# A change to a kernel

A Trainium2 kernel in raw Bass. Each change is traced through the code before it is run; then its result is given, and at the end why.

## The inputs

From the reference program:

~~~python
D_MODEL = 1024
BATCH = 1
SEQ = 512
DEPTH = 1
GRID_W = 64
CTX_LEN = 256
MIX_WIDTH = D_MODEL
HG_WIDTH = MIX_WIDTH // 2
HG_HEADS = 4
HG_KDIM = 128
HG_KEYS = HG_HEADS * HG_KDIM
HG_VDIM = HG_WIDTH // HG_HEADS
SC_WIDTH = MIX_WIDTH - HG_WIDTH
CONV_W = 3
CHUNK = 32
N_EXPERTS = 16
EC_CAPACITY = 2
EXPERT_DFF = 2 * D_MODEL
N_MOD = 6
EPS = 1e-6
IN_COLS = 3 * HG_KEYS + 2 * HG_WIDTH + 3 * SC_WIDTH
D_MIX = D_MODEL
HEAD_DIM = 64
RWKV_HEADS = 6
D_RWKV = RWKV_HEADS * HEAD_DIM
DECAY_LORA = 64
AAA_LORA = 64
GATE_LORA = 128
RWKV_LNX_EPS = 64e-5
MOBA_HEADS = 6
D_MOBA = MOBA_HEADS * HEAD_DIM
MOBA_BLOCK = 256
MOBA_TOPK = 3
MOBA_QCHUNK = 32
GMLP_GROUPS = 4
D_GMLP = GMLP_GROUPS * HEAD_DIM
GMLP_CHUNK = 128
D_FF = ((8 * D_MODEL // 3 + 255) // 256) * 256
NORM_EPS = 1e-6
A_COLS = 3 * D_RWKV + DECAY_LORA + AAA_LORA + GATE_LORA
B_COLS = 3 * D_MOBA
C_COLS = 2 * D_GMLP
D_IN = A_COLS + B_COLS + C_COLS
_first_inputs = second_inputs
_narrow_inputs = second_inputs
def setup_inputs(seed=0):
    out = dict(first_inputs(seed))
    for name, value in second_inputs(seed + 1).items():
        if name != "x":
            out[name + "_2"] = value
    for name, value in third_inputs(seed + 2).items():
        if name != "x":
            out[name + "_3"] = value
    return out
def setup_inputs(seed=0):
    import zlib
    import numpy as np
    out = dict(_drawn_inputs(seed))
    spreads = {}
    factors = {}
    for name, (base, spread) in spreads.items():
        noise = np.random.default_rng([zlib.crc32(name.encode()), seed]).standard_normal(out[name].shape)
        drawn = base * np.exp(spread * noise) if base else spread * noise
        out[name] = jnp.asarray(drawn.astype(out[name].dtype))
    for name, factor in factors.items():
        out[name] = (out[name] * factor).astype(out[name].dtype)
    return out
~~~

## The kernel

This version passes the check below. Parts that the changes do not touch are left out, as marked.

~~~python
from contextlib import ExitStack
import numpy as np
import concourse.bass as bass
from concourse import mybir
F32 = mybir.dt.float32
U32 = mybir.dt.uint32
I32 = mybir.dt.int32
ALU = mybir.AluOpType
ACT = mybir.ActivationFunctionType
AX = mybir.AxisListType
P = 128
D = 1024
T = 512
TC = 256
KD = D // P
# ... lines 16 to 20 left out
EXPERTS = 16
# ... lines 22 to 26 left out
NFF2 = 22
HEADS3 = 8
TAPS3 = 31
NFF3 = 32
INV_LEVELS = 7
WT = 32
RING = 3
EXP_CHUNKS = 3 * D * DFF1 // (P * P * WT)
PRODUCTS = [
# ... lines 36 to 57 left out
CHUNK0, BANK0 = {}, {}
_c = _b = 0
for _name, _f, _k, _banks in PRODUCTS:
    CHUNK0[_name], BANK0[_name] = _c, _b
# ... lines 62 to 65 left out
VECTORS = [
# ... lines 67 to 71 left out
    ("mix_pre3", 8), ("q_norm", 3), ("kv_norm", 2), ("conv3", 248), ("conv_b", 8), ("ln3_g", 8),
    ("ln3_b", 8), ("b_pw2", 8), ("mix_post3", 8), ("mlp_pre3", 8), ("mlp_post3", 8),
]
CONSTANTS = [
# ... lines 76 to 82 stand in the diff
    for name, n in parts:
        out[name] = (at, n)
        at += n
# ... lines 86 to 88 left out
class Semaphores:
# ... lines 90 to 95 left out
    def next(self, reader, name, step=1):
        self.seen[reader, name] = self.seen.get((reader, name), 0) + step
        return self.seen[reader, name]
def three_blocks(nc, x_in, ctx_in, vec_in, const_in, levels_in, pos_in, w_in, out):
    with ExitStack() as stack:
        S = Semaphores(nc, stack)
        sb = lambda name, shape, dt=F32: stack.enter_context(nc.sbuf_tensor(name, shape, dt))
        ring = sb("ring", [P, RING, WT, P])
        X = sb("X", [P, KD, T])
        H = sb("H", [P, KD, T])
        A = sb("A", [P, ARENA, T])
        vec = sb("vec", [P, NV])
        con = sb("con", [P, NC])
        small = sb("small", [P, 512])
        PS = stack.enter_context(nc.psum_tensor("PS", [P, 8, T], F32))
        def vcol(name, j, n=1):
            return vec[:, VOFF[name][0] + j:VOFF[name][0] + j + n]
        def ccol(name, j=0, n=1):
# ... lines 114 to 123 stand in the diff
        SMX = small[:, 192:204].rearrange("p (a t) -> p a t", t=TT)
        AFF = small[:, 256:320].rearrange("p (t e) -> p t e", e=EXPERTS)
        ICOL, GCOL = small[:, 204:212], small[:, 212:220]
        SLOT = small[:, 204:220].rearrange("p (c j) -> p c j", c=2)
        TOPV, TOPI = small[0:16, 320:384], small[0:16, 384:448]
        TOPU = small[:, 448:512].bitcast(U32)[0:16, :]
        def drained(eng, name, f):
            g = BANK0[name] + f
            eng.wait_ge(S[f"drained{g % 4}"], g // 4 + 1)
        def all_drained(eng, name, banks):
            for f in range(max(0, banks - 4), banks):
                drained(eng, name, f)
        def product_ready(eng, name, f):
            g = BANK0[name] + f
            eng.wait_ge(S["product"], g + 1)
            return PS[:, g % 4, :], S[f"drained{g % 4}"]
        def open_bank(name, f):
            g = BANK0[name] + f
            if g >= 4:
                nc.tensor.wait_ge(S[f"drained{g % 4}"], bank_uses(name, f))
            return PS[:, g % 4, :]
        def bank_uses(name, f):
            return (BANK0[name] + f) // 4
        def weight_tile(name, n, wide=1):
            g = CHUNK0[name] + n // WT
            if n % WT == 0:
                nc.tensor.wait_ge(S[f"loaded{g % RING}"], 16 * (g // RING + 1))
            v = ring[:, g % RING, n % WT:n % WT + wide, :]
            return v.rearrange("p a b -> p (a b)") if wide > 1 else v[:, 0, :]
        def products(name, fs, k_tiles, moving, out_width=T, tile0=0):
            begun = False
            for f in fs:
                bank = open_bank(name, f)
                for k in range(k_tiles):
                    n = tile0 + (f - fs[0]) * k_tiles + k
                    mm = nc.tensor.matmul(bank[:, 0:out_width], weight_tile(name, n), moving(k),
                                          start=k == 0, stop=k == k_tiles - 1)
                    begun = begun or n % WT == 0
                    if begun and k < k_tiles - 1:
# ... lines 163 to 177 stand in the diff
                            mm = nc.tensor.matmul(PS[:, b, :], ring[:, g % RING, j * k_tiles + k, :], moving(k),
                                                  start=k == 0, stop=k == k_tiles - 1)
# ... lines 180 to 195 stand in the diff
        def norm_squares(act, src, sq, n):
            for k in range(n):
                nc.scalar.activation(sq(k), src(k), ACT.Square).then_inc(S["squared"], 1)
        def norm_sum(pe, sq, n, bank, stat=None):
            for k in range(n):
                pe.wait_ge(S["squared"], S.next("pe", "squared"))
                mm = nc.tensor.matmul(bank, ones if stat is None else stat, sq(k), start=k == 0, stop=k == n - 1)
            mm.then_inc(S["summed"], 1)
        def norm_power(act, bank, r, width, eps_col=None, scale=None):
            act.wait_ge(S["summed"], S.next("act", "summed"))
            link(act, "act", nc.scalar.activation(r, bank, ACT.Ln, bias=eps if eps_col is None else eps_col,
                                                  scale=1.0 / width))
            nc.scalar.activation(r, r, ACT.Exp, scale=-0.5).then_inc(S["rstd"], 1)
        a = lambda n: A[:, n, :]
        Q, GB, ZF, I1, G1, GC, V1 = 0, 4, 8, 16, 20, 24, 28
        CZ = A[:, 32:38, :].rearrange("p a t -> p (a t)")
# ... lines 212 to 224 left out
        def first_sync(sp):
            sp.dma_start(vec[:, :], vec_in).then_inc(S["inputs"], 16)
            sp.dma_start(con[:, :], const_in).then_inc(S["inputs"], 16)
            sp.dma_start(X[:, :, :], x_in).then_inc(S["inputs"], 16)
            sp.dma_start(CX, ctx_in).then_inc(S["inputs"], 16)
            for g in range(RING):
                sp.dma_start(ring[:, g, :, :], w_in[g].rearrange("p (a b) -> p a b", b=P)).then_inc(S[f"loaded{g}"], 16)
# ... lines 232 to 250 left out
        def first_tensor(pe):
# ... lines 252 to 320 left out
            pe.wait_ge(S["h_ready"], S.next("pe", "h_ready"))
# ... lines 322 to 326 left out
            for k in range(8):
                bank = open_bank("tok1", k)
                for tt in range(TT):
                    mm = nc.tensor.transpose(bank[:, tt * P:(tt + 1) * P], H[:, k, tt * P:(tt + 1) * P], ident)
                    if k == tt == 0:
                        mm.then_inc(S["chunk_used"], 1)
                mm.then_inc(S["product"], 1)
# ... lines 334 to 339 left out
            nc.tensor.transpose(PS[0:CAP, 7, 64:64 + EXPERTS], TOPV, ident[0:EXPERTS, 0:EXPERTS]).then_inc(S["top_t"], 1)
# ... lines 341 to 344 left out
            all_drained(pe, "tok1", 8)
            pe.wait_ge(S["pick"], 1)
            for k in range(8):
# ... lines 348 to 355 stand in the diff
        KI = (a(45), a(46))
        KE = (a(47), a(48))
        KET = (a(49), a(50))
# ... lines 359 to 556 left out
        YS = A[:, 14:16, :].rearrange("p a t -> p (a t)")
        PUT = A[:, 16, :]
# ... lines 559 to 564 left out
        def gather_tile(pe, k, i=None):
            half = k // 4
            if k % 4 == 0 and i is not None:
                pe.wait_ge(S["comb_out"], i * 8 + (7 + half))
            for tt in range(TT):
                mm = nc.tensor.matmul(PS[:, 2 + half, k % 4 * P:(k % 4 + 1) * P], HTOK[:, tt, k * P:(k + 1) * P],
# ... lines 571 to 577 stand in the diff
            if k < 2:
# ... lines 579 to 585 stand in the diff
        def experts_tensor(pe):
            pe.sem_inc(S["hid_turned"], 4)
            g0 = CHUNK0["experts"]
            with pe.Fori(0, EXPERTS // 2) as i:
                for b in range(2):
                    at = lambda per, n: i * (2 * per) + (b * per + n)
                    chunk = [12 * b]
                    def arrive():
# ... lines 594 to 601 left out
                        pe.wait_ge(S[f"loaded{g % RING}"], i * (24 // RING * 16) + 16 * (g // RING + 1))
# ... lines 603 to 625 left out
                    for c in range(4):
                        for k in range(8):
# ... lines 628 to 636 left out
                            if k % 4 == 3:
                                mm.then_inc(S["chunk_used"], 1)
# ... lines 639 to 645 left out
        def experts_act(act):
            act.sem_inc(S["silu"], 2)
            act.sem_inc(S["turned_out"], 2)
            with act.Fori(0, EXPERTS // 2) as i:
                for b in range(2):
                    at = lambda per, n: i * (2 * per) + (b * per + n)
                    def turned(c):
                        act.wait_ge(S["hid_turned"], at(4, c + 5))
                        if c == 0:
                            act.wait_ge(S["chunk_used"], expert_chunks(i, EXP_CHUNKS * b))
                        nc.scalar.activation(HT[:, 4 * c:4 * c + 4, :].rearrange("p a b -> p (a b)"),
                                             PS[:, 4 + c % 2, 0:4 * CAP], ACT.Copy).then_inc(S["turned_out"], 1)
                    for c in range(4):
                        act.wait_ge(S["chunk_used"], expert_chunks(i, EXP_CHUNKS * b + 2 * c + 2))
                        act.wait_ge(S["hid"], at(4, c + 1))
                        nc.scalar.activation(SG[c % 2], PS[0:CAP, c % 2, :], ACT.Silu).then_inc(S["silu"], 1)
# ... lines 662 to 664 left out
                act.wait_ge(S["gath"], i * 2 + 4)
                gathered_act(act)
        def gathered_act(act):
# ... lines 668 to 676 stand in the diff
            with dve.Fori(0, EXPERTS // 2) as i:
                for b in range(2):
                    at = lambda per, n: i * (2 * per) + (b * per + n)
# ... lines 680 to 698 left out
                    dve.wait_ge(S["chunk_used"], expert_chunks(i, EXP_CHUNKS * (b + 1)))
# ... lines 700 to 703 left out
        def first_act(act):
            act.wait_ge(S["inputs"], 64)
            nc.scalar.activation(SILU_C.rearrange("p a b -> p (a b)"), vcol("c2", 0, 16), ACT.Silu).then_inc(S["silu_c"], 1)
# ... lines 707 to 712 left out
            nc.scalar.activation(OMLB, LB, ACT.Identity, scale=-1.0, bias=ccol("ones", 0)).then_inc(S["lb"], 1)
            for e, (f, w) in enumerate(WIN1):
                if on_act(f):
                    bank, done = product_ready(act, "win1", e)
                    func = ACT.Copy if f < 4 else ACT.Silu if f >= 16 else ACT.Sigmoid
                    dst = CZ[:, (f - 4) * TC:(f - 3) * TC] if w else a(dest1(f))
                    nc.scalar.activation(dst, bank[:, 0:TC] if w else bank, func).then_inc(done, 1)
                if f == 11 and w:
                    act.wait_ge(S["cgate"], 1)
                    nc.scalar.activation(CL, CF, ACT.Ln).then_inc(S["clog"], 1)
                if f == 3:
                    act.wait_ge(S["crem"], 1)
                    nc.scalar.activation(CF, CF, ACT.Exp).then_inc(S["cexp"], 1)
# ... lines 726 to 731 left out
            for k in range(8):
                drained(act, "wout1", k)
                nc.scalar.activation(H[:, k, :], X[:, k, :], ACT.Square).then_inc(S["squared"], 1)
# ... lines 735 to 738 left out
            for k in range(8):
                bank, done = product_ready(act, "tok1", k)
                nc.scalar.activation(HTOK[:, :, k * P:(k + 1) * P], bank.rearrange("p (a b) -> p a b", b=P), ACT.Copy
                                     ).then_inc(done, 1)
# ... lines 743 to 752 stand in the diff
                u, y, z = a(GC + k), a(GB + k), a(V1 + k)
                link(dve, "dve", nc.vector.tensor_tensor(u, u, z, ALU.mult))
                link(dve, "dve", nc.vector.tensor_scalar(z, u, vcol("conv1", 4 + k), None, ALU.mult))
                link(dve, "dve", nc.vector.scalar_tensor_tensor(grid(z)[:, :, 1:], grid(u)[:, :, :-1], vcol("conv1", k),
# ... lines 757 to 760 left out
        def first_dve(dve):
            dve.wait_ge(S["inputs"], 64)
            nc.vector.tensor_tensor(LBD, vcol("lb", 0, 8), vcol("lb", 8, 8), ALU.subtract).then_inc(S["lb_diff"], 1)
# ... lines 764 to 781 left out
            for dst, src, r, w in ((H, X, RX, 0), (HC, CX, RC, 1)):
                dve.wait_ge(S["rstd"], S.next("dve", "rstd"))
# ... lines 784 to 789 left out
            for e, (f, w) in enumerate(WIN1):
                if not on_act(f):
                    bank, done = product_ready(dve, "win1", e)
                    dst = CZ[:, (f - 4) * TC:(f - 3) * TC] if w else a(dest1(f))
# ... lines 794 to 806 left out
                v = nc.vector.tensor_tensor_scan(c(CF, b), ccol("onerow", 0, TC), c(CL, b), 0.0, ALU.mult, ALU.add)
# ... lines 808 to 825 left out
            for k in range(8):
                bank, done = product_ready(dve, "wout1", k)
# ... lines 828 to 868 left out
            nc.vector.memset(IDX[:, 2 * T:2 * T + 2 * CAP], -1.0)
            nc.vector.memset(PUT, 0.0).then_inc(S["put"], 1)
            nc.vector.memset(YS, 0.0).then_inc(S["y_out"], 1)
            for half in range(2):
# ... lines 873 to 897 stand in the diff
                if k not in waited:
                    pe.wait_ge(S["h_ready"], base + k + 1)
# ... lines 900 to 914 stand in the diff
                    nc.vector.scalar_tensor_tensor(H[:, k, :], H[:, k, :], vcol(gain, k), R2, ALU.mult, ALU.mult
                                                   ).then_inc(S["scaled"], 1)
                if k:
                    dve.wait_ge(S["scaled"], S.next("dve", "scaled"))
                    nc.vector.tensor_tensor(X[:, k - 1, :], X[:, k - 1, :], H[:, k - 1, :], ALU.add
# ... lines 920 to 928 stand in the diff
        def attention_tensor(pe, s, heads, parts, v_tok, rows):
            def score(h, qt):
                n = (qt + 1) * P
# ... lines 932 to 979 left out
        def attention_dve(dve, s, heads, scale):
# ... lines 981 to 986 left out
            for u in range(TT * heads):
# ... lines 988 to 992 left out
                nc.vector.tensor_scalar(ANM[:, u:u + 1], AMX[:, u:u + 1], -scale, None, ALU.mult).then_inc(S[s + "max"], 1)
# ... lines 994 to 999 left out
        GVTOK = A[:, 39:41, :].rearrange("p a t -> p (a t)").rearrange("p (t c) -> p t c", t=TT)
        WS = a(41)
        GSQ = (a(42), a(43))
# ... lines 1003 to 1010 stand in the diff
            mm.then_inc(S["g_mean"], 1)
            norm_sum(pe, lambda k: GSQ[k], 2, PS[:, 5, :])
# ... lines 1013 to 1027 left out
            pe.wait_ge(S["m_vtok"], 3)
            pe.wait_ge(S["g_out"], 2)
            attention_tensor(pe, "m_", HEADS2, moba_parts, lambda h, kt: MVTOK[:, kt, 64 * h:64 * h + 64], half64)
# ... lines 1031 to 1045 stand in the diff
            for j in range(2):
                act.wait_ge(S["g_centre"], j + 1)
                nc.scalar.activation(GSQ[j], a(MG + j), ACT.Square).then_inc(S["squared"], 1)
            norm_power(act, PS[:, 5, :], a(44), 2 * P)
# ... lines 1050 to 1053 left out
            for j in range(3):
                act.wait_ge(S["m_v"], j + 1)
                nc.scalar.activation(MVTOK[:, :, j * P:(j + 1) * P], as_tiles(PS[:, 1 + j, :]), ACT.Copy
# ... lines 1057 to 1073 stand in the diff
                                    ccol("le", 0, P).unsqueeze(1).to_broadcast([P, 4, P]), ALU.mult)
            all_drained(dve, "win2", 24)
            dve.wait_ge(S["g_mean"], 1)
# ... lines 1077 to 1079 left out
            dve.wait_ge(S["rstd"], S.next("dve", "rstd"))
# ... lines 1081 to 1085 left out
            for j in range(2):
                link(dve, "dve", nc.vector.tensor_tensor(as_tiles(GSQ[j]), as_tiles(PS[:, 4 + j, :]),
                                                         vcol("bs", j * P, P).unsqueeze(1).to_broadcast([P, TT, P]), ALU.add))
# ... lines 1089 to 1101 stand in the diff
        C = float(np.exp(-0.5))
        MID, END = P // 2 - 1, P - 1
        SW, LL, KK = (22, 23, 24), (25, 26, 27), (28, 29, 30)
        EX = ((37, 38, 39), (40, 41, 42), (43, 44, 45))
        BI, KX = (46, 47, 48), (KT2, KT2 + 1, KT2 + 2)
# ... lines 1107 to 1117 left out
        def rwkv_tensor(pe):
            pe.wait_ge(S["lora_in"], 2)
            for f in range(6):
                bank = open_bank("lora2", f)
                rows = slice(0, 64) if f < 3 else slice(64, 128)
                nc.tensor.matmul(bank, vec[rows, VOFF["w2a2"][0] + f % 3 * P:VOFF["w2a2"][0] + (f % 3 + 1) * P],
                                 A[rows, LO, :], start=True, stop=True).then_inc(S["product"], 1)
            for p in range(3):
                pe.wait_ge(S["squared"], S.next("pe", "squared"))
# ... lines 1127 to 1224 left out
        def rwkv_act(act):
# ... lines 1226 to 1228 left out
            for f in range(6):
                bank, done = product_ready(act, "lora2", f)
                dst, b = (SW[f], "w0") if f < 3 else (BI[f - 3], "a0")
# ... lines 1232 to 1268 left out
        def rwkv_dve(dve):
# ... lines 1270 to 1309 left out
            for m in range(24):
                dve.wait_ge(S["within"], m + 1)
                src = PS[:, m % 4, :].rearrange("p (q t) -> p q t", q=4)
                dst = SC2[m // 4][:, m % 4, :, :]
# ... lines 1314 to 1365 left out
            for p in range(3):
                y = a(KX[p])
                dve.wait_ge(S["rstd"], S.next("dve", "rstd"))
                link(dve, "dve", nc.vector.scalar_tensor_tensor(y, y, vcol("lnx_g", p), a(34 + p), ALU.mult, ALU.mult))
                link(dve, "dve", nc.vector.scalar_tensor_tensor(y, y, vcol("lnx_b", p), a(37 + p), ALU.add, ALU.add))
            for p in range(3):
                bank, done = product_ready(dve, "gate2", p)
                nc.vector.tensor_tensor(a(RT + p), a(KX[p]), bank, ALU.mult).then_inc(done, 1)
            for p in range(3):
                drained(dve, "gate2", p)
# ... lines 1376 to 1380 left out
        TWO_PI = (6.28125, 8117 / 2.0 ** 22, float(2 * np.pi - 6.28125 - 8117 / 2.0 ** 22))
        ROUND = 1.5 * 2.0 ** 23
        full = lambda h: slice(0, P)
# ... lines 1384 to 1391 stand in the diff
            products("uqkv3", range(12), 3, lambda k: a(CQ + k))
            products("uqkv3", range(12, 20), 2, lambda k: a(CKV + k), tile0=36)
            for f in range(20, 28):
# ... lines 1395 to 1400 left out
                mm.then_inc(S["product"], 1)
            all_drained(pe, "uqkv3", 28)
            for j in range(5):
                src = KROPE if j == 4 else QR + j
                mm = nc.tensor.matmul(PS[:, (4, 5, 6, 7, 0)[j], :], ccol("swap", 0, P), a(src), start=True, stop=True)
                if j == 0:
                    mm.then_inc(S["chunk_used"], 1)
# ... lines 1408 to 1414 left out
            for k in range(8):
                pe.wait_ge(S["conv"], k + 1)
                mm = nc.tensor.matmul(PS[:, 4, :], ones, a(GLU_B + k), start=k == 0, stop=k == 7)
            mm.then_inc(S["conv_mean"], 1)
            norm_sum(pe, lambda k: a(GLU_A + k), 8, PS[:, 5, :])
            pe.wait_ge(S["conv_act"], 8)
# ... lines 1421 to 1435 stand in the diff
                drained(act, "win3a", f)
                nc.scalar.activation(a(24 + f), a(f), ACT.Square).then_inc(S["squared"], 1)
            norm_power(act, PS[:, 5, :], a(30), 3 * P)
# ... lines 1439 to 1442 left out
            for f in range(0, 28):
                if f % 2 == 0:
                    bank, done = product_ready(act, "uqkv3", f)
                    nc.scalar.activation(third_uqkv(f), bank, ACT.Copy).then_inc(done, 1)
            attention_act(act, "l_", HEADS3, 192 ** -0.5, lambda h: a(QN + h), full)
            for k in range(8):
                bank, done = product_ready(act, "wo3", k)
                nc.scalar.activation(a(YA + k), bank, ACT.Copy).then_inc(done, 1)
            for f in range(30):
                bank, done = product_ready(act, "win3b", f)
                dst = a(8 + f) if f < 14 else a(GA3 + f - 14) if f < 22 else a(GC3 + f - 22)
                nc.scalar.activation(dst, bank, ACT.Copy if f < 6 else ACT.Sigmoid).then_inc(done, 1)
            for k in range(8):
                act.wait_ge(S["conv_centre"], k + 1)
                nc.scalar.activation(a(GLU_A + k), a(GLU_B + k), ACT.Square).then_inc(S["squared"], 1)
            norm_power(act, PS[:, 5, :], R2, D)
# ... lines 1459 to 1477 stand in the diff
            for dst, shift in ((SIN, 0.0), (COS, 0.25)):
                link(dve, "dve", nc.vector.tensor_scalar(a(NUM), a(ANG), 1 / (2 * np.pi), shift, ALU.mult, ALU.add))
                link(dve, "dve", nc.vector.tensor_scalar(a(NUM), a(NUM), ROUND, ROUND, ALU.add, ALU.subtract))
# ... lines 1481 to 1484 left out
                nc.vector.tensor_scalar(a(dst), a(dst), -3.1415925, None, ALU.max).then_inc(S["angles"], 1)
            dve.wait_ge(S["rotary"], 1)
            link(dve, "dve", nc.vector.tensor_scalar(a(SIN), a(SIN), ccol("sgn", 0), None, ALU.mult))
            for base, n, r, gain in ((CQ, 3, 30, "q_norm"), (CKV, 2, 31, "kv_norm")):
                dve.wait_ge(S["rstd"], S.next("dve", "rstd"))
# ... lines 1490 to 1492 left out
            for f in range(28):
                if f % 2:
                    bank, done = product_ready(dve, "uqkv3", f)
                    nc.vector.tensor_copy(third_uqkv(f), bank).then_inc(done, 1)
# ... lines 1497 to 1504 left out
            for k0 in range(0, 8, 2):
                for k in (k0, k0 + 1):
                    drained(dve, "win3b", 6 + k)
# ... lines 1508 to 1530 left out
            dve.wait_ge(S["rstd"], S.next("dve", "rstd"))
# ... lines 1532 to 1534 left out
            for k in range(8):
                bank, done = product_ready(dve, "pw3", k)
                nc.vector.scalar_tensor_tensor(a(GC3 + k), bank, vcol("b_pw2", k), a(GC3 + k), ALU.add, ALU.mult
# ... lines 1538 to 1549 stand in the diff
        block = stack.enter_context(nc.Block())
# ... lines 1551 to 1559 stand in the diff
            second_tensor(pe)
            third_tensor(pe)
        @block.scalar
        def _(act):
# ... lines 1564 to 1567 left out
        def _(dve):
# ... lines 1569 to 1572 left out
        def _(pool):
# ... lines 1574 to 1609 left out
    return np.concatenate(out, axis=0)
# ... lines 1611 to 1636 left out
    return np.ascontiguousarray(np.concatenate([col[name] for name, _ in VECTORS], axis=1))
def constants():
# ... lines 1639 to 1649 left out
    c = {
        "ident": f(row == colm), "ones": f(np.ones((P, P))), "ones64": f(row // 64 == colm // 64),
        "le": f(row <= colm), "lt": f(row < colm),
        "blk_le": f((row // 32 == colm // 32) & (row <= colm)),
        "blk_ge": f((row // 32 == colm // 32) & (row >= colm)),
        "future": f(np.where(colm > row, -1e30, 0.0)), "swap": f(swap),
# ... lines 1656 to 1665 stand in the diff
    c = np.concatenate([c[name] for name, _ in CONSTANTS], axis=1)
    return np.ascontiguousarray(c), f(np.concatenate(level + levelt, axis=1))
def kernel(**inputs):
# ... lines 1669 to 1684 left out
~~~

## The check

Each version is built for the chip and then run in the instruction-level simulator with its race detector on. The run must end, and the outputs must be finite and agree with the reference within bounds. A version can fail by a data race, a semaphore race, a deadlock, NaN or inf, wrong values, a read of memory that it has not written, or a refusal by the build. The simulator fills memory that was never written with NaN and refuses most reads of bytes that still belong to an earlier tile.

## Change 1, to the kernel above

~~~diff
--- before.py
+++ after.py
@@ -76,7 +76,7 @@
     ("ident", 128), ("ones", 128), ("ones64", 128), ("le", 128), ("lt", 128), ("future", 128),
     ("swap", 128), ("eps", 4), ("invf", 1), ("sgn", 1),
     ("blk_le", 128), ("blk_ge", 128), ("iota", 512), ("reset", 512), ("tok", 4), ("own16", 16),
-    ("vblk", 4), ("onerow", 512),
+    ("vblk", 4), ("onerow", 512), ("mean", 128),
 ]
 def offsets(parts):
     at, out = 0, {}
@@ -114,10 +114,12 @@
             return con[:, COFF[name][0] + j:COFF[name][0] + j + n]
         ident, ones, ones64 = ccol("ident", 0, P), ccol("ones", 0, P), ccol("ones64", 0, P)
         eps = ccol("eps", 0)
+        mean = ccol("mean", 0, P)
         MOD = small[:, 0:96].rearrange("p (m w) -> p m w", w=2)
         GM = small[:, 96:112].rearrange("p (k w) -> p k w", w=2)
         GF = small[:, 112:120]
         LB, OMLB = small[:, 120:128], small[:, 128:136]
+        GAIN12 = small[:, 136:144]
         SILU_C = small[:, 136:152].rearrange("p (k w) -> p k w", w=2)
         DEC = small[:, 152:184].rearrange("p (b n) -> p b n", n=NCHUNK1)
         LBD = small[:, 184:192]
@@ -163,15 +165,15 @@
                         mm.then_inc(S["chunk_used"], 1)
                         begun = False
                 mm.then_inc(S["product"], 1)
-        def products_loop(name, moving, rounds, k_tiles=8):
+        def products_loop(name, moving, rounds, f0=0, k_tiles=8):
             per = WT // k_tiles
-            assert (RING * per) % 4 == 0 or rounds == 1
+            assert (RING * per) % 4 == 0 and f0 % per == 0
             with nc.tensor.Fori(0, rounds) as i:
                 for s in range(RING):
-                    g = CHUNK0[name] + s
+                    g = CHUNK0[name] + f0 // per + s
                     nc.tensor.wait_ge(S[f"loaded{g % RING}"], i * 16 + 16 * (g // RING + 1))
                     for j in range(per):
-                        f = s * per + j
+                        f = f0 + s * per + j
                         b = (BANK0[name] + f) % 4
                         nc.tensor.wait_ge(S[f"drained{b}"], i * (RING * per // 4) + bank_uses(name, f))
                         for k in range(k_tiles):
@@ -180,16 +182,29 @@
                             if j == k == 0:
                                 mm.then_inc(S["chunk_used"], 1)
                         mm.then_inc(S["product"], 1)
-        def linear(name, moving):
-            _, nf, _, _ = next(p for p in PRODUCTS if p[0] == name)
-            per_round = RING * WT // 8
-            rounds = nf // per_round
+        def first_products(pe, name, raw, sums, norm_at=5):
+            base = S.next("pe", "raw", 8) - 8
+            banks = [open_bank(name, f) for f in range(4)]
+            for k in range(8):
+                pe.wait_ge(S["raw"], base + k + 1)
+                for f in range(4):
+                    mm = nc.tensor.matmul(banks[f], weight_tile(name, 8 * f + k), raw(k), start=k == 0, stop=k == 7)
+                    if k == f == 0:
+                        mm.then_inc(S["chunk_used"], 1)
+                    if k == 7:
+                        mm.then_inc(S["product"], 1)
+                if k == norm_at:
+                    for n, tile in enumerate(sums):
+                        pe.wait_ge(S["sumsq"], S.next("pe", "sumsq"))
+                        nc.tensor.matmul(PS[:, 5 + n, :], mean, tile, start=True, stop=True).then_inc(S["mean"], 1)
+        def other_products(name, moving, nf):
+            rounds = (nf - 4) // (RING * WT // 8)
+            f0 = 4 + rounds * (RING * WT // 8)
             if rounds > 1:
-                products_loop(name, moving, rounds)
-                rest = range(rounds * per_round, nf)
-                products(name, rest, 8, moving, tile0=rounds * per_round * 8)
+                products_loop(name, moving, rounds, f0=4)
+                products(name, range(f0, nf), 8, moving, tile0=8 * f0)
             else:
-                products(name, range(nf), 8, moving)
+                products(name, range(4, nf), 8, moving, tile0=32)
         def link(eng, engine, ins):
             ins.then_inc(S[f"{engine}_step"], 1)
             eng.wait_ge(S[f"{engine}_step"], S.next(engine, f"{engine}_step"))
@@ -348,8 +363,7 @@
                 gather_tile(pe, k)
             experts_tensor(pe)
             for k in range(8):
-                combine_tile(pe, k, EXPERTS // 2)
-            norm_sum(pe, lambda k: H[:, k, :], 8, PS[:, 5, :])
+                combine_tile(pe, k, EXPERTS // 2, 6)
         TF, LF, PR, CU, RE = a(32), a(33), a(34), a(35), a(36)
         TK = (a(37), a(38))
         QD = (a(41), a(42), a(43), a(44))
@@ -571,7 +585,7 @@
                                       PICK[:, tt, :], start=tt == 0, stop=tt == TT - 1)
             if k % 4 == 3:
                 mm.then_inc(S["gath"], 1)
-        def combine_tile(pe, k, i):
+        def combine_tile(pe, k, i, bank=2):
             if k == 0:
                 pe.wait_ge(S["y_out"], i * 2 + 1)
                 pe.wait_ge(S["put"], i + 1)
@@ -579,7 +593,7 @@
                 pe.wait_ge(S["gath_out"], i * 2 + (k + 1))
             else:
                 pe.wait_ge(S["comb_out"], i * 8 + (k - 1))
-            nc.tensor.matmul(PS[:, 2 + k % 2, :], YS[:, k * P:(k + 1) * P], PUT, start=True, stop=True
+            nc.tensor.matmul(PS[:, bank + k % 2, :], YS[:, k * P:(k + 1) * P], PUT, start=True, stop=True
                              ).then_inc(S["comb"], 1)
         def expert_chunks(i, n):
             return i * (2 * EXP_CHUNKS) + (CHUNK0["experts"] + 1 + n)
@@ -668,9 +682,9 @@
             for half in range(2):
                 nc.scalar.activation(XS[:, 4 * half:4 * half + 4, :].rearrange("p k s -> p (k s)"), PS[:, 2 + half, :],
                                      ACT.Copy).then_inc(S["gath_out"], 1)
-        def combined_dve(dve, k, i):
+        def combined_dve(dve, k, i, bank=2):
             dve.wait_ge(S["comb"], i * 8 + (k + 1))
-            nc.vector.scalar_tensor_tensor(X[:, k, :], PS[:, 2 + k % 2, :], MOD[:, 40 + k, 0:1], X[:, k, :], ALU.mult, ALU.add
+            nc.vector.scalar_tensor_tensor(X[:, k, :], PS[:, bank + k % 2, :], MOD[:, 40 + k, 0:1], X[:, k, :], ALU.mult, ALU.add
                                            ).then_inc(S["comb_out"], 1)
         def experts_dve(dve):
             dve.sem_inc(S["hid"], 2)
@@ -743,10 +757,6 @@
             act.wait_ge(S["gath"], 2)
             gathered_act(act)
             experts_act(act)
-            for k in range(8):
-                act.wait_ge(S["comb_out"], 4 * EXPERTS + k + 1)
-                nc.scalar.activation(H[:, k, :], X[:, k, :], ACT.Square).then_inc(S["squared"], 1)
-            norm_power(act, PS[:, 5, :], a(52), D)
         def convolution_dve(dve):
             grid = lambda t: t.rearrange("p (r w) -> p r w", w=GRID_W)
             for k in range(4):
@@ -873,25 +883,22 @@
                 v = nc.vector.tensor_copy(IDX[:, half * T:(half + 1) * T], PS[:, 4 + half, :])
             link(dve, "dve", v)
             experts_dve(dve)
-            for k in range(8):
-                combined_dve(dve, k, EXPERTS // 2)
+            nc.vector.tensor_tensor(GAIN12, vcol("norm_final", 0, 8), vcol("pre_mix", 0, 8), ALU.mult
+                                    ).then_inc(S["gain12"], 1)
+            for k in range(8):
+                combined_dve(dve, k, EXPERTS // 2, 6)
             dve.wait_ge(S["comb_out"], 4 * EXPERTS + 8)
-            dve.wait_ge(S["rstd"], S.next("dve", "rstd"))
-            for k in range(8):
-                nc.vector.scalar_tensor_tensor(X[:, k, :], X[:, k, :], vcol("norm_final", k), a(52), ALU.mult, ALU.mult
-                                               ).then_inc(S["x_new"], 1)
         DUMMYC = small[:, 252:253]
         R2 = a(52)
         LEVELS = con[:, COFF["blk_le"][0]:COFF["blk_le"][0] + 2 * INV_LEVELS * P]
         level = lambda n, turned: LEVELS[:, (turned * INV_LEVELS + n) * P:(turned * INV_LEVELS + n + 1) * P]
         as_tiles = lambda v: v.rearrange("p (a b) -> p a b", b=P)
-        def pre_norm_act(act):
+        def pre_norm_act(act, gain, raw):
             for k in range(8):
                 act.wait_ge(S["x_new"], S.next("act", "x_new"))
-                nc.scalar.activation(H[:, k, :], X[:, k, :], ACT.Square).then_inc(S["squared"], 1)
-            norm_power(act, PS[:, 5, :], R2, D)
-        def pre_norm_tensor(pe):
-            norm_sum(pe, lambda k: H[:, k, :], 8, PS[:, 5, :])
+                nc.scalar.activation(raw(k), X[:, k, :], ACT.Identity, scale=vcol(gain, k)).then_inc(S["raw"], 1)
+                nc.scalar.activation(H[:, k, :], X[:, k, :], ACT.Square).then_inc(S["xsq"], 1)
+            power_act(act)
         def normed_input(pe):
             base, waited = S.next("pe", "h_ready", 8) - 8, set()
             def tile(k):
@@ -900,15 +907,44 @@
                     waited.add(k)
                 return H[:, k, :]
             return tile
-        def pre_norm_dve(dve, gain):
+        def square_sum_dve(dve, sq, each):
+            base = S.next("dve", "xsq", 8 * each) - 8 * each
+            add = lambda to, of: nc.vector.tensor_tensor(sq(to), sq(to), sq(of), ALU.add)
+            for k in range(0, 8, 2):
+                dve.wait_ge(S["xsq"], base + each * (k + 2))
+                v = add(k, k + 1)
+            link(dve, "dve", v)
+            add(0, 2)
+            link(dve, "dve", add(4, 6))
+            add(0, 4).then_inc(S["sumsq"], 1)
+        def power_act(act):
+            nc.scalar.preload_act_table(ACT.Ln)
+            act.wait_ge(S["mean"], S.next("act", "mean"))
+            link(act, "act", nc.scalar.activation(R2, PS[:, 5, :], ACT.Ln, bias=eps))
+            nc.scalar.activation(R2, R2, ACT.Exp, scale=-0.5).then_inc(S["rstd"], 1)
+        def pre_norm_dve(dve, raw):
+            square_sum_dve(dve, lambda k: H[:, k, :], 1)
             dve.wait_ge(S["rstd"], S.next("dve", "rstd"))
             for k in range(8):
-                nc.vector.scalar_tensor_tensor(H[:, k, :], X[:, k, :], vcol(gain, k), R2, ALU.mult, ALU.mult
-                                               ).then_inc(S["h_ready"], 1)
-        def post_norm_dve(dve, name, gain):
+                nc.vector.tensor_tensor(H[:, k, :], raw(k), R2, ALU.mult).then_inc(S["h_ready"], 1)
+        def first_out_dve(dve, name, f, dst):
+            bank, done = product_ready(dve, name, f)
+            return nc.vector.tensor_tensor(dst, bank, R2, ALU.mult).then_inc(done, 1)
+        def post_norm_tensor(pe, sq):
+            pe.wait_ge(S["msum"], S.next("pe", "msum"))
+            nc.tensor.matmul(PS[:, 5, :], mean, sq(0), start=True, stop=False)
+            pe.wait_ge(S["msq"], S.next("pe", "msq", 8))
+            nc.tensor.matmul(PS[:, 5, :], mean, sq(7), start=False, stop=True).then_inc(S["mean"], 1)
+        def post_norm_dve(dve, name, gain, sq):
             for k in range(8):
                 bank, done = product_ready(dve, name, k)
+                dve.wait_ge(S["msq"], S.next("dve", "msq"))
                 nc.vector.tensor_copy(H[:, k, :], bank).then_inc(done, 1)
+                if 0 < k < 6:
+                    link(dve, "dve", nc.vector.tensor_tensor(sq(0), sq(0), sq(k), ALU.add))
+                elif k == 6:
+                    nc.vector.tensor_tensor(sq(0), sq(0), sq(k), ALU.add).then_inc(S["msum"], 1)
+            drained(dve, name, 7)
             dve.wait_ge(S["rstd"], S.next("dve", "rstd"))
             for k in range(9):
                 if k < 8:
@@ -920,9 +956,50 @@
                                             ).then_inc(S["x_new"], 1)
         def post_norm_act(act, name, sq):
             for k in range(8):
-                drained(act, name, k)
-                nc.scalar.activation(sq(k), H[:, k, :], ACT.Square).then_inc(S["squared"], 1)
-            norm_power(act, PS[:, 5, :], R2, D)
+                bank, _ = product_ready(act, name, k)
+                nc.scalar.activation(sq(k), bank, ACT.Square).then_inc(S["msq"], 1)
+            power_act(act)
+        def block1_norms_act(act):
+            act.wait_ge(S["gain12"], 1)
+            for k in range(8):
+                act.wait_ge(S["comb_out"], 4 * EXPERTS + k + 1)
+                nc.scalar.activation(RAW(k), X[:, k, :], ACT.Identity, scale=GAIN12[:, k:k + 1]).then_inc(S["raw"], 1)
+                nc.scalar.activation(H[:, k, :], X[:, k, :], ACT.Square).then_inc(S["xsq"], 1)
+                nc.scalar.activation(a(32 + k), X[:, k, :], ACT.Square, scale=vcol("norm_final", k)).then_inc(S["xsq"], 1)
+            S.next("act", "x_new", 8)
+            nc.scalar.preload_act_table(ACT.Ln)
+            act.wait_ge(S["mean"], S.next("act", "mean", 2))
+            nc.scalar.activation(R2, PS[:, 6, :], ACT.Ln, bias=ccol("eps", 3))
+            link(act, "act", nc.scalar.activation(a(50), PS[:, 5, :], ACT.Ln, bias=eps))
+            nc.scalar.activation(R2, R2, ACT.Exp, scale=-0.5).then_inc(S["rstd"], 1)
+            nc.scalar.activation(a(50), a(50), ACT.Exp, scale=-0.5).then_inc(S["rstd"], 1)
+        def block1_norms_dve(dve):
+            base = S.next("dve", "xsq", 16) - 16
+            add = lambda t: nc.vector.tensor_tensor(t[0], t[0], t[1], ALU.add)
+            one, two = lambda j, k: (H[:, j, :], H[:, k, :]), lambda j, k: (a(32 + j), a(32 + k))
+            for k in range(0, 8, 2):
+                dve.wait_ge(S["xsq"], base + 2 * k + 4)
+                add(one(k, k + 1))
+                v = add(two(k, k + 1))
+            link(dve, "dve", v)
+            add(one(0, 2))
+            add(two(0, 2))
+            add(one(4, 6))
+            link(dve, "dve", add(two(4, 6)))
+            link(dve, "dve", add(two(0, 4)))
+            add(one(0, 4)).then_inc(S["sumsq"], 1)
+            dve.wait_ge(S["sumsq"], S.next("dve", "sumsq"))
+            nc.vector.scalar_tensor_tensor(a(32), H[:, 0, :], eps, a(32), ALU.mult, ALU.add).then_inc(S["sumsq"], 1)
+            dve.wait_ge(S["rstd"], S.next("dve", "rstd"))
+            for k in range(8):
+                nc.vector.tensor_tensor(H[:, k, :], RAW(k), R2, ALU.mult).then_inc(S["h_ready"], 1)
+        def block1_out_dve(dve):
+            dve.wait_ge(S["rstd"], S.next("dve", "rstd"))
+            for k in range(8):
+                nc.vector.scalar_tensor_tensor(X[:, k, :], X[:, k, :], vcol("norm_final", k), a(50), ALU.mult, ALU.mult
+                                               ).then_inc(S["x_new"], 1)
+        RAW = lambda k: a(24 + k)
+        RAW3 = lambda k: a(32 + k)
         PROB = A[:, 24:28, :]
         PT_ = (A[:, 28:32, :], A[:, 32:36, :])
         AMX, ANM, ASUM, AREC = (small[:, 256 + 32 * j:288 + 32 * j] for j in range(4))
@@ -1003,8 +1080,8 @@
         MIX2 = [RT, RT + 1, RT + 2, MQ, MQ + 1, MQ + 2, MU, MU + 1]
         moba_parts = lambda h: [(A[half64(h), MQ + h // 2, :], A[half64(h), MK + h // 2, :])]
         def second_tensor(pe):
-            pre_norm_tensor(pe)
-            linear("win2", normed_input(pe))
+            first_products(pe, "win2", RAW, (H[:, 0, :], a(32)))
+            other_products("win2", normed_input(pe), 24)
             all_drained(pe, "win2", 24)
             for j in range(2):
                 mm = nc.tensor.matmul(PS[:, 4, :], ones, a(MG + j), start=j == 0, stop=j == 1)
@@ -1031,15 +1108,15 @@
             rwkv_tensor(pe)
             pe.wait_ge(S["mixed2"], PAIRS2)
             products("wout2", range(8), 8, lambda k: a(MIX2[k]))
-            norm_sum(pe, lambda k: a(24 + k), 8, PS[:, 5, :])
-            pre_norm_tensor(pe)
-            linear("ffin2", normed_input(pe))
+            post_norm_tensor(pe, RAW)
+            first_products(pe, "ffin2", RAW, (H[:, 0, :],))
+            other_products("ffin2", normed_input(pe), 2 * NFF2)
             all_drained(pe, "ffin2", 2 * NFF2)
             products("ffout2", range(8), NFF2, lambda k: a(k))
-            norm_sum(pe, lambda k: a(24 + k), 8, PS[:, 5, :])
+            post_norm_tensor(pe, RAW)
         def second_act(act):
-            pre_norm_act(act)
-            for f in range(24):
+            block1_norms_act(act)
+            for f in range(4, 24):
                 if f >= 20 or f % 2:
                     bank, done = product_ready(act, "win2", f)
                     nc.scalar.activation(a(f), bank, ACT.Gelu_apprx_tanh if f >= 20 else ACT.Copy).then_inc(done, 1)
@@ -1057,17 +1134,25 @@
                                      ).then_inc(S["m_vtok"], 1)
             attention_act(act, "m_", HEADS2, 64 ** -0.5, lambda h: A[half64(h), MQ + h // 2, :], half64)
             rwkv_act(act)
-            post_norm_act(act, "wout2", lambda k: a(24 + k))
-            pre_norm_act(act)
-            for j in range(NFF2):
+            post_norm_act(act, "wout2", RAW)
+            pre_norm_act(act, "pre_ffn", RAW)
+            for j in range(2):
+                drained(act, "ffin2", 2 * j)
+                nc.scalar.activation(a(22 + j), a(22 + j), ACT.Silu).then_inc(S["gate_early"], 1)
+            for j in range(2, NFF2):
                 bank, done = product_ready(act, "ffin2", 2 * j)
-                if j >= 2:
+                if j < 4:
+                    act.wait_ge(S["hid_early"], j - 1)
+                else:
                     drained(act, "ffin2", 2 * j - 3)
                 nc.scalar.activation(a(22 + j % 2), bank, ACT.Silu).then_inc(done, 1)
-            post_norm_act(act, "ffout2", lambda k: a(24 + k))
+            post_norm_act(act, "ffout2", RAW)
         def second_dve(dve):
-            pre_norm_dve(dve, "pre_mix")
-            for f in range(0, 20, 2):
+            block1_norms_dve(dve)
+            for f in range(4):
+                first_out_dve(dve, "win2", f, a(f))
+            block1_out_dve(dve)
+            for f in range(4, 20, 2):
                 bank, done = product_ready(dve, "win2", f)
                 nc.vector.tensor_copy(a(f), bank).then_inc(done, 1)
             nc.vector.tensor_tensor(as_tiles(WS), as_tiles(vcol("ws", 0, 512)),
@@ -1089,13 +1174,20 @@
                 nc.vector.tensor_tensor(a(MU + j), a(MU + j), GSQ[j], ALU.mult).then_inc(S["g_out"], 1)
             attention_dve(dve, "m_", HEADS2, 64 ** -0.5)
             rwkv_dve(dve)
-            post_norm_dve(dve, "wout2", "post_mix")
-            pre_norm_dve(dve, "pre_ffn")
-            for j in range(NFF2):
+            post_norm_dve(dve, "wout2", "post_mix", RAW)
+            pre_norm_dve(dve, RAW)
+            for j in range(2):
+                first_out_dve(dve, "ffin2", 2 * j, a(22 + j))
+                first_out_dve(dve, "ffin2", 2 * j + 1, a(j))
+            drained(dve, "ffin2", 3)
+            for j in range(2):
+                dve.wait_ge(S["gate_early"], j + 1)
+                nc.vector.tensor_tensor(a(j), a(j), a(22 + j), ALU.mult).then_inc(S["hid_early"], 1)
+            for j in range(2, NFF2):
                 bank, done = product_ready(dve, "ffin2", 2 * j + 1)
                 drained(dve, "ffin2", 2 * j)
                 nc.vector.tensor_tensor(a(j), a(22 + j % 2), bank, ALU.mult).then_inc(done, 1)
-            post_norm_dve(dve, "ffout2", "post_ffn")
+            post_norm_dve(dve, "ffout2", "post_ffn", RAW)
         def second_pool(pool):
             pool.wait_ge(S["x_new"], 8)
             pool.dma_start(LEVELS, levels_in).then_inc(S["levels"], 16)
@@ -1384,8 +1476,8 @@
         mla_parts = lambda h: [(a(QN + h), a(KN + h)),
                                (A[half64(h), QR + h // 2, :], A[half64(h), KROPE, :])]
         def third_tensor(pe):
-            pre_norm_tensor(pe)
-            products("win3a", range(8), 8, normed_input(pe))
+            first_products(pe, "win3a", RAW, (H[:, 0, :],))
+            other_products("win3a", normed_input(pe), 8)
             norm_sum(pe, lambda k: a(24 + k), 3, PS[:, 5, :])
             norm_sum(pe, lambda k: a(27 + k), 2, PS[:, 6, :])
             pe.wait_ge(S["low_rank"], 1)
@@ -1421,15 +1513,15 @@
             products("pw3", range(8), 8, lambda k: a(GLU_B + k))
             pe.wait_ge(S["merged"], 8)
             products("wout3", range(8), 8, lambda k: a(GC3 + k))
-            norm_sum(pe, lambda k: a(24 + k), 8, PS[:, 5, :])
-            pre_norm_tensor(pe)
-            linear("ff1_3", normed_input(pe))
+            post_norm_tensor(pe, RAW)
+            first_products(pe, "ff1_3", RAW3, (H[:, 0, :],))
+            other_products("ff1_3", normed_input(pe), NFF3)
             pe.wait_ge(S["hidden3"], NFF3)
             products("ff2_3", range(8), NFF3, lambda k: a(k))
-            norm_sum(pe, lambda k: a(32 + k), 8, PS[:, 5, :])
+            post_norm_tensor(pe, RAW3)
         def third_act(act):
-            pre_norm_act(act)
-            for f in range(8):
+            pre_norm_act(act, "mix_pre3", RAW)
+            for f in range(4, 8):
                 bank, done = product_ready(act, "win3a", f)
                 nc.scalar.activation(a(f), bank, ACT.Copy).then_inc(done, 1)
             for f in range(5):
@@ -1459,19 +1551,21 @@
             for k in range(8):
                 act.wait_ge(S["conv_norm"], k + 1)
                 nc.scalar.activation(a(GLU_B + k), a(GLU_B + k), ACT.Silu, bias=vcol("ln3_b", k)).then_inc(S["conv_act"], 1)
-            post_norm_act(act, "wout3", lambda k: a(24 + k))
-            pre_norm_act(act)
-            for f in range(NFF3):
+            post_norm_act(act, "wout3", RAW)
+            pre_norm_act(act, "mlp_pre3", RAW3)
+            for f in range(4, NFF3):
                 bank, done = product_ready(act, "ff1_3", f)
                 nc.scalar.activation(a(f), bank, ACT.Relu).then_inc(done, 1)
-            post_norm_act(act, "ff2_3", lambda k: a(32 + k))
+            post_norm_act(act, "ff2_3", RAW3)
         def third_uqkv(f):
             if f < 20:
                 return a(QN + f if f < 8 else QR + f - 8 if f < 12 else KN + f - 12)
             half, tt = (f - 20) // TT, (f - 20) % TT
             return VTOK3[:, tt, half * T:(half + 1) * T]
         def third_dve(dve):
-            pre_norm_dve(dve, "mix_pre3")
+            pre_norm_dve(dve, RAW)
+            for f in range(4):
+                first_out_dve(dve, "win3a", f, a(f))
             dve.wait_ge(S["positions"], 16)
             link(dve, "dve", nc.vector.tensor_copy(a(ANG), a(COS).bitcast(I32)))
             link(dve, "dve", nc.vector.tensor_scalar(a(ANG), a(ANG), ccol("invf", 0), None, ALU.mult))
@@ -1538,12 +1632,15 @@
                                                ).then_inc(done, 1)
                 drained(dve, "pw3", k)
                 nc.vector.tensor_tensor(a(GC3 + k), a(GC3 + k), a(GA3 + k), ALU.add).then_inc(S["merged"], 1)
-            post_norm_dve(dve, "wout3", "mix_post3")
-            pre_norm_dve(dve, "mlp_pre3")
+            post_norm_dve(dve, "wout3", "mix_post3", RAW)
+            pre_norm_dve(dve, RAW3)
+            for f in range(4):
+                bank, done = product_ready(dve, "ff1_3", f)
+                nc.vector.scalar_tensor_tensor(a(f), bank, 0.0, R2, ALU.max, ALU.mult).then_inc(done, 1)
             for f in range(NFF3):
                 drained(dve, "ff1_3", f)
                 nc.vector.tensor_tensor(a(f), a(f), a(f), ALU.mult).then_inc(S["hidden3"], 1)
-            post_norm_dve(dve, "ff2_3", "mlp_post3")
+            post_norm_dve(dve, "ff2_3", "mlp_post3", RAW3)
         def third_pool(pool):
             pool.wait_ge(S["x_new"], 24)
             pool.dma_start(a(COS).bitcast(I32), pos_in.partition_broadcast(P)).then_inc(S["positions"], 16)
@@ -1551,9 +1648,10 @@
         @block.sync
         def _(sp):
             first_sync(sp)
-            sp.wait_ge(S["x_new"], 40)
-            sp.dma_start(out, X[:, :, :]).then_inc(S["stored"], 16)
-            sp.wait_ge(S["stored"], 16)
+            for j in range(4):
+                sp.wait_ge(S["x_new"], 32 + 2 * j + 2)
+                sp.dma_start(out[:, 2 * j:2 * j + 2, :], X[:, 2 * j:2 * j + 2, :]).then_inc(S["stored"], 16)
+            sp.wait_ge(S["stored"], 64)
         @block.tensor
         def _(pe):
             first_tensor(pe)
@@ -1656,10 +1754,10 @@
         "iota": f(np.arange(T)[None]), "reset": f((np.arange(T) % CHUNK1 != 0)[None]),
         "tok": f(row + P * np.arange(4)[None]), "own16": f(row == np.arange(16)[None]),
         "vblk": f(row // 32 == np.arange(4)[None]),
-        "eps": f(np.array([[1e-6, 64e-5, 20 * np.log(2) / 2, 0.0]])),
+        "eps": f(np.array([[1e-6, 64e-5, 20 * np.log(2) / 2, 1e-12]])),
         "invf": (10000.0 ** (-(2 * j.astype(np.float32)) / 64)).astype(np.float32)[:, None],
         "sgn": np.where(r % 64 < 32, -1.0, 1.0).astype(np.float32)[:, None],
-        "onerow": f(np.ones((1, T))),
+        "onerow": f(np.ones((1, T))), "mean": f(np.full((P, P), 1.0 / D)),
     }
     for name, n in CONSTANTS:
         assert c[name].shape == (P, n), name
~~~

### Trace

1. Hunks in order.
- CONSTANTS, eps column 3 and `mean`: appends 128 columns to `con` and changes 0.0 to 1e-12.
- `GAIN12`: takes `small[:,136:144]`, inside `SILU_C`.
- `products_loop`, `first_products`, `other_products`: replace `linear`; banks 0-3, 5, 6; semaphores raw, sumsq, mean.
- `combine_tile`, `combined_dve`: the last combine moves to banks 6 and 7.
- Block 1 tail: norms move to `block1_norms_*` and `block1_out_dve`; a(24..39), a(50), a(52), H.
- Pre and post norms: raw, xsq, msq, msum, mean.
- ffin2: `gate_early`, `hid_early`. ff1_3 and win3a: f 0..3 go to DVE.
- Output: four DMAs on `stored`.

2. Is `mean` overwritten by the LEVELS DMA? LEVELS covers 2*7*128 = 1792 columns from `blk_le`. From there to the end of `onerow` is 128+128+512+512+4+16+4+512 = 1816, so `mean` starts at 1816. Closed. Space grows by 512 bytes; NV and ARENA are left out, so no total can be formed.

3. GAIN12 over SILU_C. SILU_C feeds the early modulation. DVE writes GAIN12 after `experts_dve(dve)`, and the modulation reads precede the first block's norm and products. Act waits `gain12` before reading it.

4. `first_products`, win2: `weight_tile(name, 8*f+k)` spans n = 0..31, exactly one chunk. n%32 is zero only at f=k=0, where the load is awaited and chunk_used is incremented once. Four groups stay open, each in its own bank because g%4 differs, so no `first_mm` clears another's bits (the Trainium skill's PSUM page: the zero region is one bank by the written quadrants). Products signal at k=7 in f order, and TensorE completes in order.

5. `other_products`: win2 (24-4)//12 = 1, so `products(range(4,24), tile0=32)`, five chunks, six in all. ffin2: 40//12 = 3, f0 = 40. The loop starts at f=4, chunk +1; trip 0 waits `bank_uses`, trip 2 adds 2*3, matching 12 banks per trip over 4; loads add 16 per trip per slot. The rest starts at tile 320, chunk 10 of 11. ff1_3: 28//12 = 2, f0 = 28, tile 224, chunk 7 of 8. win3a: 0 rounds, range(4,8). chunk_used totals stay one per chunk.

6. Final combine in banks 6/7: k=0 (i=8) waits y_out 17, which is the initial 1 plus 16, and put 9; k=1 waits gath_out 18; k=2 waits comb_out 65, the read of bank 6 at k=0. Which bank the expert output used is left out; y_out 17 is the last value of the count. Could win2's first matmuls hit an unread gather bank? Banks 2 and 3 were released by gath_out 18, already awaited. The mean into bank 6 follows sumsq, after all eight comb_out.

7. Block 1 algebra. With m1 = mean(x²) and m2 = mean((x·gf)²), the second norm is x·gf·g/sqrt(m2 + eps·m1 + eps²). DVE forms a(32) = eps·H0 + a(32); `mean` divides by D; the Ln bias is 1e-12. Exact. Waits: xsq reaches 16; k=0 wants 4, k=6 wants 16. sumsq goes 1 (H0), then 2 (a32); PE waits 1, 2 in that order into banks 5, 6. Act waits mean 2 and gives rstd twice, R2 first. DVE takes R2 first and a(50) in `block1_out_dve`.

8. Circular wait? PE stops after k=5 for sumsq. Act issues all raw and xsq before waiting on mean, and DVE needs only xsq. No cycle. X is rewritten only after the second rstd, which follows every act read of X. `S.next("act","x_new",8)` keeps act's next wait at 9.

9. Same-engine reads on DVE. The Trainium skill's VectorE page says the DRAIN does not make a read-after-write safe. In `square_sum_dve` the last first-level add is linked, then add(4,6) is linked after add(0,2), before add(0,4). In block 1 `two(0,4)` is linked and `one(0,4)` is awaited by sumsq before the scalar_tensor_tensor. The links stand on the last of each group.

10. Post norm. Act reads bank k into sq(k) and increments msq; DVE waits msq, then copies and increments done. The two engines thus never read one bank at once, and `done` covers both readers. Adds k=1..5 are linked, k=6 gives msum, and sq(7) is a second accumulating matmul after msq+8. Eight tiles are counted once each. `drained(dve,name,7)` fences the H copies before scaling.

11. Does act now write sq(k) too early, without DVE's drain? For wout2 PE waits `mixed2`; for ffout2 `all_drained`; wout3 `merged` 8; ff2_3 `hidden3` 32. Each stands behind DVE's earlier work, so product readiness carries it. ff2_3 reads a(0..31), squares go to a(32..39).

12. RAW reuse: sq in a(24..31) becomes raw in the next pre norm. Act has waited `mean`, so PE read sq(0) and sq(7), and msum covers DVE's adds. H[k] is squared after x_new k+1, the increment of the add that read H[k]. In win3a act later writes squares to a(24+f) after `drained(act,"win3a",f)`; for f=0..3 that drain follows DVE's reads of RAW. Positions go to a(COS) at x_new 24; COS is defined in lines left out. Passing code already holds squares in a(24..28) and norms in a(30), a(31) while COS is used; only a(29) would remain exposed.

13. ffin2 early part: f=0→a22, 1→a0, 2→a23, 3→a1. Act silus after drained 0 and 2; DVE multiplies after gate_early. Act at j=2 waits hid_early 1 before refilling a(22), j=3 waits 2, j=4 waits drained 5. ffout2's wait on drained 43 follows, on DVE, the writes of a(0) and a(1). ReLU times a positive R2 commutes, so `max, mult` is right.

14. Counters squared and summed lose both ends together in each norm. Bank 5 is read by act before the rstd that gates the next writer. Output: x_new 34, 36, 38, 40 match X pairs; one final wait of 64 on `stored` needs all four DMAs. Operands: each scalar_tensor_tensor has one PSUM input, per-partition scales on ACTIVATE are allowed. The Trainium skill does not say whether `preload_act_table` has restrictions.

15. Weighing: no printed line gives a race, cycle or wrong count. The riskiest new access is act reading product banks beside DVE, closed by `dve.wait_ge(S["msq"], ...)`. Remaining doubt is the arena placement in unseen lines and SBUF space. The forecast is a pass.

Verdict before the run: it passes the check (chance of passing: 79 in 100).

### Result

The version passed the check. It also gave the right result on a Trainium2 chip.

## Why change 1 passed

A near version failed with a data race:

~~~text
PsumBankConflict: PSUM bank conflict (core 0): DVE READ(PS) and the earlier PE WRITE(PS) both use PSUM bank 2, partitions 0-31, and nothing orders them: the earlier instruction is PE instruction #3231 and engine DVE is only synchronized with PE instructions through #3227.
Prior Instruction I-1931 :  PE Matmult out=[dt.float32@PS_set+1024:[[4096, 128], [1, 512]]] in=[dt.float32@A_set+12288:[[27136, 128], [1, 512]], dt.float32@ring_set+6144:[[12288, 128], [1, 128]]] start_tensor_calc=True stop_tensor_calc=False tile_size=(128, 128) tile_position=(0, 0) 
[cut]
~~~

From that version to this one:

~~~diff
--- before.py
+++ after.py
@@ -364,5 +364,5 @@
             experts_tensor(pe)
             for k in range(8):
-                combine_tile(pe, k, EXPERTS // 2)
+                combine_tile(pe, k, EXPERTS // 2, 6)
         TF, LF, PR, CU, RE = a(32), a(33), a(34), a(35), a(36)
         TK = (a(37), a(38))
@@ -586,5 +586,5 @@
             if k % 4 == 3:
                 mm.then_inc(S["gath"], 1)
-        def combine_tile(pe, k, i):
+        def combine_tile(pe, k, i, bank=2):
             if k == 0:
                 pe.wait_ge(S["y_out"], i * 2 + 1)
@@ -594,5 +594,5 @@
             else:
                 pe.wait_ge(S["comb_out"], i * 8 + (k - 1))
-            nc.tensor.matmul(PS[:, 2 + k % 2, :], YS[:, k * P:(k + 1) * P], PUT, start=True, stop=True
+            nc.tensor.matmul(PS[:, bank + k % 2, :], YS[:, k * P:(k + 1) * P], PUT, start=True, stop=True
                              ).then_inc(S["comb"], 1)
         def expert_chunks(i, n):
@@ -683,7 +683,7 @@
                 nc.scalar.activation(XS[:, 4 * half:4 * half + 4, :].rearrange("p k s -> p (k s)"), PS[:, 2 + half, :],
                                      ACT.Copy).then_inc(S["gath_out"], 1)
-        def combined_dve(dve, k, i):
+        def combined_dve(dve, k, i, bank=2):
             dve.wait_ge(S["comb"], i * 8 + (k + 1))
-            nc.vector.scalar_tensor_tensor(X[:, k, :], PS[:, 2 + k % 2, :], MOD[:, 40 + k, 0:1], X[:, k, :], ALU.mult, ALU.add
+            nc.vector.scalar_tensor_tensor(X[:, k, :], PS[:, bank + k % 2, :], MOD[:, 40 + k, 0:1], X[:, k, :], ALU.mult, ALU.add
                                            ).then_inc(S["comb_out"], 1)
         def experts_dve(dve):
@@ -887,5 +887,5 @@
                                     ).then_inc(S["gain12"], 1)
             for k in range(8):
-                combined_dve(dve, k, EXPERTS // 2)
+                combined_dve(dve, k, EXPERTS // 2, 6)
             dve.wait_ge(S["comb_out"], 4 * EXPERTS + 8)
         DUMMYC = small[:, 252:253]
~~~

The place where this could most easily have broken is the change of block. After `combine_tile(pe, k, EXPERTS // 2, 6)` the TensorE goes straight to `first_products(pe, "win2", RAW, ...)`, which opens four product banks and for its first tile waits on the `drained` counts of earlier products, the loaded weight chunk and `raw`. The first `raw` needs only `gain12`, which DVE raises before the last combine, and `comb_out` 65. The last combine tile, k=7, waits `comb_out` 64 + 6 = 70, so the reads of tiles 6 and 7 may still be pending.

In the near version those reads use `2 + k % 2`, banks 2 and 3. The message shows DVE reading bank 2 against PE #3231, with DVE synchronized only through #3227. Output offset 1024 is bank 2, and input offset 12288 is a(24), `RAW(0)`, so the write is the f=2, k=0 matmul. Of the even tiles only tile 6's read is not covered by `comb_out` 70, so the read is the combine of tile 6.

With bank 6, tiles 6 and 7 lie in banks 6 and 7, which no product uses. The next write there, the mean into `PS[:, 5 + n, :]` for n=1, waits `sumsq`, which DVE raises after `comb_out` 72. The Trainium skill's PSUM page gives the rule: two engines on one bank and quadrant must be ordered.

The kernel before the change used banks 2 and 3 safely, since `norm_sum` waited on eight squares, each behind its `comb_out`.

The trace in hindsight. Step 6 came closest. It noted the move to banks 6 and 7 and closed the mean into bank 6, but asked only about "an unread gather bank". It never asked about DVE's combine reads of tiles 6 and 7, which the move protects, and step 15 named another access as riskiest. Step 14 is false: "each scalar_tensor_tensor has one PSUM input"; the ones in `block1_out_dve` and on a(32) have none. Steps 3, 6, 11 and 12 partly rested on left-out lines (modulation reads, expert banks, earlier arena readers, COS). The pass settles the doubts about space and arena placement, and `preload_act_table` was accepted.

To carry over. When a norm between two phases is removed so that matmuls start on partial inputs, list the PSUM reads the old waits covered. Check that each of them is either awaited or in a bank the new matmuls do not open.
